# Rework of the output-norm token sums, the mixer's paired head scaling, and the final gain, scale and store stage

A Trainium2 kernel in raw Bass, reviewed for correctness before it was run.

## The reference

~~~python
import jax, jax.numpy as jnp
from jax import lax
import numpy as np
D_MODEL = 2048
BATCH = 1
SEQ = 256
DEPTH = 1
N_META = 16
D_LRU = D_MODEL // 2
N_LRU_HEADS = 16
LRU_BLOCK = D_LRU // N_LRU_HEADS
LRU_CONV_WIDTH = 4
LRU_C = 8.0
D_SCONV = D_MODEL - D_LRU
N_SCONV_GROUPS = 16
SCONV_BLOCK = D_SCONV // N_SCONV_GROUPS
SCONV_WIDTH = 3
D_FF = ((8 * D_MODEL // 3 + 127) // 128) * 128
IN_COLS = 2 * D_LRU + 3 * D_SCONV
EPS = 1e-6
kernel_name = "hymba_lru_shortconv_macaron"
def rmsnorm(x, g):
    xf = x.astype(jnp.float32)
    y = xf * lax.rsqrt(jnp.mean(xf * xf, axis=-1, keepdims=True) + EPS)
    return (y * g.astype(jnp.float32)).astype(x.dtype)
def group_rmsnorm(x, g, n_groups):
    b, t, c = x.shape
    xf = x.astype(jnp.float32).reshape(b, t, n_groups, c // n_groups)
    y = xf * lax.rsqrt(jnp.mean(xf * xf, axis=-1, keepdims=True) + EPS)
    return (y.reshape(b, t, c) * g.astype(jnp.float32)).astype(x.dtype)
def causal_depthwise_conv(x, w):
    k = w.shape[0]
    return lax.conv_general_dilated(
        x, w[:, None, :].astype(x.dtype), window_strides=(1,),
        padding=[(k - 1, 0)], dimension_numbers=("NWC", "WIO", "NWC"),
        feature_group_count=x.shape[-1])
def swiglu(x, w_gate, w_up, w_down):
    return (jax.nn.silu(x @ w_gate) * (x @ w_up)) @ w_down
def rg_lru(x, w_a, b_a, w_x, b_x, lam):
    bn, t, c = x.shape
    xh = x.reshape(bn, t, N_LRU_HEADS, LRU_BLOCK)
    gate_a = jax.nn.sigmoid(jnp.einsum("bthi,hij->bthj", xh, w_a).reshape(bn, t, c) + b_a)
    gate_x = jax.nn.sigmoid(jnp.einsum("bthi,hij->bthj", xh, w_x).reshape(bn, t, c) + b_x)
    log_a = -LRU_C * gate_a.astype(jnp.float32) * jax.nn.softplus(-lam.astype(jnp.float32))
    a = jnp.exp(log_a)
    mult = jnp.sqrt(-jnp.expm1(2.0 * log_a))
    u = mult * (gate_x * x).astype(jnp.float32)
    def combine(left, right):
        a_l, b_l = left
        a_r, b_r = right
        return a_r * a_l, a_r * b_l + b_r
    _, h = lax.associative_scan(combine, (a, u), axis=1)
    return h.astype(x.dtype)
def setup_inputs(seed: int = 0) -> dict:
    key = jax.random.key(seed)
    ks = iter(jax.random.split(key, 40))
    f32 = jnp.float32
    L = DEPTH
    def nrm(shape, fan_in):
        return jax.random.normal(next(ks), shape, f32) * (fan_in ** -0.5)
    def gain(shape):
        return 1.0 + 0.02 * jax.random.normal(next(ks), shape, f32)
    def bias(shape):
        return 0.01 * jax.random.normal(next(ks), shape, f32)
    x = jax.random.normal(next(ks), (BATCH, SEQ, D_MODEL), f32)
    meta_tokens = jax.random.normal(next(ks), (N_META, D_MODEL), f32)
    a_c = jax.random.uniform(next(ks), (L, D_LRU), f32, 0.9, 0.999)
    s = a_c ** (1.0 / LRU_C)
    lru_lambda = jnp.log(s) - jnp.log1p(-s)
    return {
        "x": x,
        "meta_tokens": meta_tokens,
        "ffn1_pre_g": gain((L, D_MODEL)),
        "ffn1_w_gate": nrm((L, D_MODEL, D_FF), D_MODEL),
        "ffn1_w_up": nrm((L, D_MODEL, D_FF), D_MODEL),
        "ffn1_w_down": nrm((L, D_FF, D_MODEL), D_FF),
        "ffn1_post_g": gain((L, D_MODEL)),
        "mix_pre_g": gain((L, D_MODEL)),
        "w_in": nrm((L, D_MODEL, IN_COLS), D_MODEL),
        "lru_conv_w": nrm((L, LRU_CONV_WIDTH, D_LRU), LRU_CONV_WIDTH),
        "lru_conv_b": bias((L, D_LRU)),
        "lru_w_a": nrm((L, N_LRU_HEADS, LRU_BLOCK, LRU_BLOCK), LRU_BLOCK),
        "lru_b_a": bias((L, D_LRU)),
        "lru_w_x": nrm((L, N_LRU_HEADS, LRU_BLOCK, LRU_BLOCK), LRU_BLOCK),
        "lru_b_x": bias((L, D_LRU)),
        "lru_lambda": lru_lambda,
        "sconv_w": nrm((L, SCONV_WIDTH, D_SCONV), SCONV_WIDTH),
        "lru_out_g": gain((L, D_LRU)),
        "sconv_out_g": gain((L, D_SCONV)),
        "w_out": nrm((L, D_MODEL, D_MODEL), D_MODEL),
        "mix_post_g": gain((L, D_MODEL)),
        "ffn2_pre_g": gain((L, D_MODEL)),
        "ffn2_w_gate": nrm((L, D_MODEL, D_FF), D_MODEL),
        "ffn2_w_up": nrm((L, D_MODEL, D_FF), D_MODEL),
        "ffn2_w_down": nrm((L, D_FF, D_MODEL), D_FF),
        "ffn2_post_g": gain((L, D_MODEL)),
    }
def reference(x, meta_tokens, ffn1_pre_g, ffn1_w_gate, ffn1_w_up, ffn1_w_down, ffn1_post_g,
              mix_pre_g, w_in, lru_conv_w, lru_conv_b, lru_w_a, lru_b_a, lru_w_x, lru_b_x,
              lru_lambda, sconv_w, lru_out_g, sconv_out_g, w_out, mix_post_g,
              ffn2_pre_g, ffn2_w_gate, ffn2_w_up, ffn2_w_down, ffn2_post_g):
    bn = x.shape[0]
    meta = jnp.broadcast_to(meta_tokens.astype(x.dtype)[None], (bn, N_META, x.shape[-1]))
    h = jnp.concatenate([meta, x], axis=1)
    splits = [D_LRU, 2 * D_LRU, 2 * D_LRU + D_SCONV, 2 * D_LRU + 2 * D_SCONV]
    for l in range(DEPTH):
        f = swiglu(rmsnorm(h, ffn1_pre_g[l]), ffn1_w_gate[l], ffn1_w_up[l], ffn1_w_down[l])
        h = h + 0.5 * rmsnorm(f, ffn1_post_g[l])
        u = rmsnorm(h, mix_pre_g[l])
        z = u @ w_in[l]
        y_lru, x_lru, b_sc, c_sc, v_sc = jnp.split(z, splits, axis=-1)
        x_lru = causal_depthwise_conv(x_lru, lru_conv_w[l]) + lru_conv_b[l]
        lru_out = rg_lru(x_lru, lru_w_a[l], lru_b_a[l], lru_w_x[l], lru_b_x[l], lru_lambda[l])
        lru_out = lru_out * jax.nn.gelu(y_lru, approximate=True)
        sc_out = b_sc * causal_depthwise_conv(c_sc * v_sc, sconv_w[l])
        mixed = jnp.concatenate([
            group_rmsnorm(lru_out, lru_out_g[l], N_LRU_HEADS),
            group_rmsnorm(sc_out, sconv_out_g[l], N_SCONV_GROUPS)], axis=-1)
        h = h + rmsnorm(mixed @ w_out[l], mix_post_g[l])
        f = swiglu(rmsnorm(h, ffn2_pre_g[l]), ffn2_w_gate[l], ffn2_w_up[l], ffn2_w_down[l])
        h = h + 0.5 * rmsnorm(f, ffn2_post_g[l])
    return h[:, N_META:]
_drawn_inputs = setup_inputs
def setup_inputs(seed=0):
    import zlib
    import numpy as np
    out = dict(_drawn_inputs(seed))
    spreads = {}
    factors = {'ffn1_pre_g': 3.208,
     'ffn1_post_g': 4.467,
     'lru_b_a': 32.358,
     'lru_b_x': 23.774,
     'lru_out_g': 24.857,
     'sconv_out_g': 24.209,
     'mix_post_g': 11.487,
     'ffn2_pre_g': 18.35,
     'ffn2_post_g': 34.022}
    for name, (base, spread) in spreads.items():
        noise = np.random.default_rng([zlib.crc32(name.encode()), seed]).standard_normal(out[name].shape)
        drawn = base * np.exp(spread * noise) if base else spread * noise
        out[name] = __import__('jax').numpy.asarray(drawn.astype(out[name].dtype))
    for name, factor in factors.items():
        out[name] = (out[name] * factor).astype(out[name].dtype)
    return out
~~~

## The kernel before

This version passed the check below.

Parts that the change does not touch are left out, as marked.

~~~python
from contextlib import ExitStack
import concourse.bass as bass
from concourse import mybir
ALU = mybir.AluOpType
ACT = mybir.ActivationFunctionType
AX = mybir.AxisListType
F32 = mybir.dt.float32
F32R = mybir.dt.float32r
P = 128
RING = 4
META, SEQ, D = 16, 256, 2048
T = META + SEQ
KT = D // P
FT = 5504 // P
CHUNKS = (16, 16, FT - 32)
CHUNK0 = (0, 16, 32)
UB = 16
LT = 8
HEAD = 64
EPS = 1e-6
GELU_CUBIC = 0.044715
GELU_SIGMOID = 2.0 * 0.7978845608028654
CV0 = META - 2
def ffn_plan(unit, out, hid):
    plan = []
    for nf in CHUNKS:
# ... lines 27 to 29 left out
        hid += nf
    return plan, unit, out, hid
FFN1, IN_U, IN_O, HID1 = ffn_plan(0, 0, 0)
OUT_U, OUT_O = IN_U + 5 * LT, IN_O + 5 * LT
FFN2, UNITS, OUTPUTS, _ = ffn_plan(OUT_U + KT, OUT_O + KT, HID1)
LAST_DOWN = CHUNKS[2]
SPLIT_AT = 4
WARM_START, WARM_SQUARE, WARM_ROOT = 18, 4, 16
SUM_BLOCK = 14
PIECES = ((0, 2), (2, 4), (4, 8), (8, 12), (12, 16))
VEC = {}
_at = 0
for _name, _n in (("ffn1_pre_g", KT), ("ffn1_post_g", KT), ("mix_pre_g", KT), ("mix_post_g", KT),
                  ("ffn2_pre_g", KT), ("ffn2_post_g", KT), ("lru_conv_w", 4 * LT), ("lru_conv_b", LT),
                  ("lru_b_a", LT), ("lru_b_x", LT), ("lru_lambda", LT), ("sconv_w", 3 * LT),
                  ("lru_out_g", LT), ("sconv_out_g", LT)):
    VEC[_name] = _at
    _at += _n
NVEC = _at
DECAY_POS, DECAY_NEG = NVEC, NVEC + LT
SCRATCH = NVEC + 2 * LT
EPS_COL = SCRATCH + 4 * LT
VCOLS = EPS_COL + 1
def outputs_through(j):
    return -(-UB * (j + 1) // LAST_DOWN)
def hymba_layer_kernel(nc, xt, weights, gates, vectors, out):
    with ExitStack() as ctx:
        at = [16512]
        def sb(name, shape, dt=F32, offset=None):
            size = 4
            for n in shape[1:]:
# ... lines 61 to 65 left out
        def sem(name):
            return ctx.enter_context(nc.semaphore(name))
# ... lines 68 to 88 left out
        mat = [facc_at]
        def over(name, shape):
            size = 4
            for n in shape[1:]:
# ... lines 93 to 99 left out
        y3 = over("y3", [P, SEQ])
        bz = over("bz", [P, SEQ])
        cz = over("cz", [P, T - CV0])
        cv = over("cv", [P, T - CV0])
        decay = over("decay", [P, T])
        inject = over("inject", [P, T])
        o_lru = over("o_lru", [P, SEQ])
        o_sc = over("o_sc", [P, SEQ])
        head_sq = over("head_sq", [P, 2, SEQ])
        assert mat[0] <= facc_at + 4 * KT * T, mat[0] - facc_at
        gx, scan, gy = tu, tg, sq
        bank = [nc.alloc_psum_tensor(f"bank{n}", [P, 512], F32) for n in range(8)]
        GATE_A, GATE_X, HEAD_SUM, TOKEN_SUM = bank[4], bank[5], bank[6], bank[7]
        raw_in = [sem(f"raw_in{n}") for n in range(RING)]
        pair_in = [sem(f"pair_in{n}") for n in range(len(PIECES))]
        pair_hi_done = sem("pair_hi_done")
        pair_lo_done = sem("pair_lo_done")
# ... lines 117 to 157 left out
        act_order = sem("act_order")
        dve_order = sem("dve_order")
        exp_lambda_done = sem("exp_lambda_done")
        lambda_abs_ready = sem("lambda_abs_ready")
        decay_rate_ready = sem("decay_rate_ready")
        eps_set = sem("eps_set")
        out_ready = sem("out_ready")
        stored = sem("stored")
        def col(name, k=0):
            c = (VEC[name] if isinstance(name, str) else name) + k
            return vec[:, bass.ds(c, 1)] if not isinstance(c, int) else vec[:, c:c + 1]
        def psum(o, n):
            return bank[o % RING][:, 0:n]
# ... lines 171 to 176 left out
        def _(sp):
            def load_unit(v, slot):
                sp.dma_start(raw[:, slot], weights[v]).then_inc(raw_in[slot], 16)
            for n, (k0, k1) in enumerate(PIECES):
                part = slice(k0 * P, k1 * P)
                for v in range(2):
                    sp.dma_start(raw[:, v, part], weights[v][:, part]).then_inc(pair_in[n], 16)
            for v in range(2, RING):
                load_unit(v, v)
            loops = (UNITS - RING) // RING
            with sp.Fori(0, loops) as i:
                for j in range(RING):
                    sp.wait_ge(w_lo_done, i * RING + (j + 1))
                    src = weights[bass.ds(i * RING + (RING + j), 1)].rearrange("a p n -> (a p) n")
                    sp.dma_start(raw[:, j], src).then_inc(raw_in[j], 16)
            for v in range(RING + loops * RING, UNITS):
                sp.wait_ge(w_lo_done, v - RING + 1)
                load_unit(v, v % RING)
            for k in range(0, KT, 2):
                sp.wait_ge(out_ready, k // 2 + 1)
                sp.dma_start(out[:, k:k + 2, :], facc[:, k:k + 2, META:T]).then_inc(stored, 16)
            sp.wait_ge(stored, KT // 2 * 16)
        @block.gpsimd
        def _(pool):
            pool.memset(ones[:], 1.0)
            pool.memset(zx[:, 0:3], 0.0)
            pool.memset(gate_diag[:], 0.0)
            pool.memset(head_ones[:], 0.0).then_inc(consts_set, 1)
            pool.wait_ge(consts_set, 1)
            pool.memset(head_ones[0:HEAD, 0:HEAD], 1.0)
            pool.memset(head_ones[HEAD:P, HEAD:P], 1.0).then_inc(consts_set, 1)
            pool.wait_ge(ssum_ready, 3)
            pool.dma_start(gate_w[:], gates).then_inc(gate_w_in, 16)
            pool.wait_ge(gate_w_in, 16)
            for t in range(LT):
                if t:
                    pool.wait_ge(gates_done, t)
                pool.tensor_copy(gate_diag[0:HEAD, :, 0:HEAD], gate_w[0:HEAD, :, t, :])
                pool.tensor_copy(gate_diag[HEAD:P, :, HEAD:P], gate_w[HEAD:P, :, t, :]).then_inc(gate_diag_ready, 1)
        @block.tensor
        def _(pe):
            def three(o, slot, b, mov_hi, mov_lo, first, last):
                hi, lo = w_hi[:, slot, b * P:(b + 1) * P], w_lo[:, slot, b * P:(b + 1) * P]
                acc = psum(o, mov_hi.shape[-1])
# ... lines 221 to 225 left out
            def unit_ready(u, i=0):
                pe.wait_ge(w_lo_done, i * RING + (u + 1))
            def bank_free(o, i=0):
                if not isinstance(i, int) or o >= RING:
                    pe.wait_ge(out_taken, i * RING + (o - RING + 1))
            def unit(u, o, hi, lo, c0, c1, i=0, ready=(), between=None):
                unit_ready(u, i)
                bank_free(o, i)
                for k in range(UB):
                    if k in ready:
                        pe.wait_ge(*ready[k])
                    if between and k == between[0]:
                        between[1]()
                    three(o, u % RING, k, hi[:, k, c0:c1], lo[:, k, c0:c1], k == 0, k == UB - 1)
            def first_four(u, o, hi, lo, cols, ready, order=range(UB), after=None):
                order, together, lag = list(order), 12, 5
                steps = []
# ... lines 243 to 248 left out
                for at, (s, n) in enumerate(steps):
                    k, (c0, c1) = order[n], cols[s]
                    if n == 0:
                        unit_ready(u + s)
                        bank_free(o + s)
                    if s == 0 and k in ready:
                        pe.wait_ge(*ready[k])
                    three(o + s, (u + s) % RING, k, hi[:, k, c0:c1], lo[:, k, c0:c1], n == 0, n == UB - 1)
                    if after and at == after[0]:
                        after[1]()
            def token_sum(count, c0):
                pe.wait_ge(ssum_ready, count)
                pe.matmul(TOKEN_SUM[:, c0:T], ones[:], ssum[:, c0:T], start=True, stop=True).then_inc(token_sum_done, 1)
            def keep_warm(n):
                for _ in range(n):
                    pe.matmul(HEAD_SUM[:, 0:P], ones[:], head_ones[:], start=True, stop=True)
            def operand_tiles(first):
                return {k: (x_lo_done, first + k + 1) for k in range(KT)}
            def ffn(plan, c0, operand, sums):
                n = T - c0
                for c, q in enumerate(plan):
                    u, o, units = q["gu_u"], q["gu_o"], 2 * q["nf"]
                    if c == 0:
                        if u == 0:
                            for g, (k0, k1) in enumerate(PIECES):
                                if k1 < UB:
                                    pe.wait_ge(pair_lo_done, 2 * (g + 1))
                                else:
                                    unit_ready(1)
                                for k in range(k0, k1):
                                    pe.wait_ge(x_lo_done, k + 1)
                                    for v in range(2):
                                        three(v, v, k, x_hi[:, k], x_lo[:, k], k == 0, k == UB - 1)
# ... lines 282 to 301 left out
                    else:
                        for m in range(KT):
                            bank_free(o + m)
                            for k in range(nf):
                                b = m * nf + k
                                if b % UB == 0:
                                    unit_ready(u + b // UB)
                                if m == 0 and k in late:
                                    pe.wait_ge(*late[k])
                                three(o + m, (u + b // UB) % RING, b % UB, hid_hi[:, k, 0:n], hid_lo[:, k, 0:n],
                                      k == 0, k == nf - 1)
                keep_warm(WARM_SQUARE)
                token_sum(sums + 1, c0)
                if plan is FFN1:
                    keep_warm(WARM_ROOT)
            def head_products(t):
                pe.wait_ge(xc_ready, t + 1)
                pe.wait_ge(gate_diag_ready, t + 1)
                pe.matmul(GATE_A[:, 0:T], gate_diag[:, 0, :], xc[:], start=True, stop=True)
                pe.matmul(GATE_X[:, 0:T], gate_diag[:, 1, :], xc[:], start=True, stop=True).then_inc(gates_done, 1)
            def head_sums(t):
                pe.wait_ge(head_sq_done, t + 1)
                pe.matmul(HEAD_SUM[:, :], head_ones[:], head_sq[:].rearrange("p a t -> p (a t)"),
                          start=True, stop=True).then_inc(head_sum_done, 1)
            pe.wait_ge(consts_set, 2)
            keep_warm(WARM_START)
            ffn(FFN1, 0, 0, 1)
            cols = [(0, T), (META, T), (META, T), (CV0, T), (CV0, T)]
            first_four(IN_U, IN_O, x_hi, x_lo, cols, operand_tiles(KT))
            unit(IN_U + 4, IN_O + 4, x_hi, x_lo, *cols[4], between=(SUM_BLOCK, lambda: token_sum(3, 0)))
            for t in range(1, LT):
                u, o = IN_U + 5 * t, IN_O + 5 * t
                for z in range(5):
                    between = (1, lambda: head_products(0)) if t == 1 and z == 1 else None
                    unit(u + z, o + z, x_hi, x_lo, *cols[z], between=between)
                    if z == (3 if t == 1 else 2):
                        head_products(t)
                        head_sums(t - 1)
            order = [*range(LT - 2), *range(LT, 2 * LT - 2), LT - 2, 2 * LT - 2, LT - 1, 2 * LT - 1]
            first_four(OUT_U, OUT_O, hid_hi, hid_lo, [(META, T)] * RING,
                       {0: (mixed_lo_done, LT - 2), LT - 2: (mixed_lo_done, LT - 1), LT - 1: (mixed_lo_done, LT)},
                       order, after=(29, lambda: head_sums(LT - 1)))
            with pe.Fori(0, KT // RING - 1) as i:
                for j in range(RING):
                    unit(OUT_U + RING + j, OUT_O + RING + j, hid_hi, hid_lo, META, T, i)
            keep_warm(WARM_SQUARE)
            token_sum(4, META)
            keep_warm(WARM_ROOT)
            ffn(FFN2, META, 2 * KT, 5)
        @block.scalar
        def _(act):
            links = [0]
            def link(instruction):
                links[0] += 1
                instruction.then_inc(act_order, 1)
                act.wait_ge(act_order, links[0])
            def split_head(v, used, i=0):
                slot = v % RING
                act.wait_ge(raw_in[slot], i * 16 + 16 * (v // RING + (1 if slot > 1 else 0)))
                if used:
                    act.wait_ge(out_done, i * RING + used)
                act.activation(w_hi[:, slot], raw[:, slot], ACT.Copy).then_inc(w_hi_done, 1)
            def root(count, c0):
                act.wait_ge(token_sum_done, count)
                act.activation(rms[:, c0:T], TOKEN_SUM[:, c0:T], ACT.Sqrt, bias=col(EPS_COL),
                               scale=1.0 / D).then_inc(root_done, 1)
            def operand_head(k, gain, c0):
                act.activation(x_hi[:, k, c0:T], h[:, k, c0:T], ACT.Copy, scale=col(gain, k)).then_inc(x_hi_done, 1)
            def square_h(k, c0):
                act.activation(facc[:, k, c0:T], h[:, k, c0:T], ACT.Square).then_inc(h_sq_done, 1)
            def operand_heads(gain, c0, renewed):
                for k in range(KT):
                    act.wait_ge(h_ready, renewed + k + 1)
                    operand_head(k, gain, c0)
                    square_h(k, c0)
            def gate_up(u, o, f, k, n, i=0, last=False):
                split_head(u + RING, o + 1, i)
                act.wait_ge(out_taken, i * RING + (o + 1))
                act.activation(sq[:, 0:n], tg[:, 0:n], ACT.Silu).then_inc(silu_done, 1)
                if last:
                    act.wait_ge(hidden_ready, f + 1)
                    hidden_head(k, n)
                split_head(u + 1 + RING, o + 2, i)
                if not last:
                    act.wait_ge(hidden_ready, i * 2 + (f + 1))
                    hidden_head(k, n)
            def first_two(u, o, f, n, c0, sums, scaled):
                if u == 0:
                    for k in range(KT // 2):
# ... lines 391 to 399 left out
                for k in range(2):
                    act.wait_ge(raw_scaled, scaled + k + 1)
                    act.activation(sq[:, 0:n], tg[:, 0:n], ACT.Silu).then_inc(silu_done, 1)
                    act.wait_ge(hidden_ready, f + k + 1)
                    hidden_head(k, n)
            def hidden_head(k, n):
                act.activation(tile_of(hid_hi, k, 0, n), tu[:, 0:n], ACT.Copy).then_inc(hid_hi_done, 1)
            def square_output(k, c0, o, first, i=0):
                act.wait_ge(out_taken, i * RING + (o + 1))
                act.wait_ge(sq_added, i * RING + (first + 1))
                act.activation(sq[:, c0:T], tile_of(facc, k, c0), ACT.Square).then_inc(sq_done, 1)
            def ffn(plan, c0, squares, sums, scaled):
                n = T - c0
                for c, q in enumerate(plan):
                    u, o, f0, nf = q["gu_u"], q["gu_o"], q["f0"], q["nf"]
                    first = 0
                    if c == 0:
                        first_two(u, o, f0, n, c0, sums, scaled)
# ... lines 418 to 425 left out
                    if nf == UB:
# ... lines 427 to 429 left out
                        if plan is FFN1 and c == 0:
                            act.wait_ge(lambda_abs_ready, 1)
                            act.activation(vec[:, SCRATCH:SCRATCH + LT], vec[:, SCRATCH:SCRATCH + LT], ACT.Exp,
                                           scale=-1.0).then_inc(exp_lambda_done, 1)
                        continue
                    act.preload_act_table(ACT.Sqrt)
                    m = 0
                    for j in range(nf):
                        done = outputs_through(j)
                        while m < done:
                            if m == done - 1 and u + j + RING < UNITS and j < nf - 1:
                                split_head(u + j + RING, o + done)
                            square_output(m, c0, o + m, squares + m)
                            m += 1
                    root(sums + 1, c0)
                    if u + nf - 1 + RING < UNITS:
                        split_head(u + nf - 1 + RING, o + KT)
            act.dma_start(vec[:, 0:NVEC], vectors).then_inc(vec_in, 16)
            for g, (k0, k1) in enumerate(PIECES):
                act.dma_start(h[:, k0:k1, :], xt[:, k0:k1, :]).then_inc(x_in[g], 16)
            act.preload_act_table(ACT.Sqrt)
            act.wait_ge(vec_in, 16)
            for g, (k0, k1) in enumerate(PIECES):
# ... lines 453 to 457 left out
                for v in range(2):
                    act.activation(w_hi[:, v, part], raw[:, v, part], ACT.Copy).then_inc(
                        pair_hi_done if k1 < UB else w_hi_done, 1)
            split_head(2, 0)
            split_head(3, 0)
            act.wait_ge(eps_set, 1)
            ffn(FFN1, 0, 0, 1, 0)
            operand_heads("mix_pre_g", 0, 0)
            def square_lru(t):
                act.wait_ge(lru_out_ready, t + 1)
                act.activation(head_sq[:, 0, :], o_lru[:], ACT.Square).then_inc(head_sq_done, 1)
            def head_root(t):
                act.wait_ge(head_sum_done, t + 1)
                act.activation(head_sq[:].rearrange("p a t -> p (a t)"), HEAD_SUM[:, :], ACT.Sqrt, bias=col(EPS_COL),
                               scale=1.0 / HEAD).then_inc(head_root_done, 1)
            def mixed_heads(t):
                act.wait_ge(mixed_ready, t + 1)
                act.activation(hid_hi[:, t, META:T], o_lru[:], ACT.Copy, scale=col("lru_out_g", t))
                act.activation(hid_hi[:, LT + t, META:T], o_sc[:], ACT.Copy,
                               scale=col("sconv_out_g", t)).then_inc(mixed_hi_done, 1)
            split_head(IN_U + RING, IN_O + 1)
            split_head(IN_U + 1 + RING, IN_O + 2)
            root(3, 0)
            split_head(IN_U + 2 + RING, IN_O + 3)
            def gates(t):
                act.wait_ge(gates_done, t + 1)
# ... lines 484 to 486 left out
                link(act.activation(decay[:], decay[:], ACT.Exp, scale=col(DECAY_NEG, t)))
                act.activation(scan[:], decay[:], ACT.Square).then_inc(decay_ready, 1)
                if t == LT - 1:
                    split_head(IN_U + 5 * t + 3 + RING, IN_O + 5 * t + 4)
# ... lines 491 to 494 left out
            def tap0(t):
                act.activation(xc[:], zx[:, 0:T], ACT.Identity, bias=col("lru_conv_b", t),
                               scale=col("lru_conv_w", t)).then_inc(tap0_done, 1)
            def square_y():
                act.activation(y3[:], yz[:], ACT.Square, scale=GELU_CUBIC ** 0.5).then_inc(y_sq_done, 1)
            def gelu_gate(t):
                act.wait_ge(y3_ready, t + 1)
                act.activation(gy[:, 0:SEQ], y3[:], ACT.Sigmoid, scale=GELU_SIGMOID).then_inc(gelu_gate_done, 1)
            def square_sc(t):
                act.wait_ge(sc_out_ready, t + 1)
                act.activation(head_sq[:, 1, :], o_sc[:], ACT.Square)
            act.wait_ge(raw_scaled, 3)
            tap0(0)
            act.wait_ge(raw_scaled, 4)
            square_y()
            split_head(IN_U + 3 + RING, IN_O + 4)
            split_head(IN_U + 4 + RING, IN_O + 5)
            gelu_gate(0)
# ... lines 513 to 541 left out
                split_head(OUT_U + j + RING, OUT_O + j + 1)
                square_output(j, META, OUT_O + j, KT + j)
            square_output(KT - 1, META, OUT_O + KT - 1, 2 * KT - 1)
            root(4, META)
            split_head(OUT_U + KT - 1 + RING, OUT_O + KT)
            operand_heads("ffn2_pre_g", META, KT)
            ffn(FFN2, META, 2 * KT, 5, 4)
        @block.vector
        def _(dve):
            links = [0]
            def link(instruction):
                links[0] += 1
                instruction.then_inc(dve_order, 1)
                dve.wait_ge(dve_order, links[0])
            def split_rest(v, i=0):
                slot = v % RING
                dve.wait_ge(w_hi_done, i * RING + (v + 1))
                dve.tensor_tensor(w_lo[:, slot], raw[:, slot], w_hi[:, slot].bitcast(F32),
                                  ALU.subtract).then_inc(w_lo_done, 1)
            def operand_rest(k, gain, c0, first):
                dve.wait_ge(x_hi_done, first + k + 1)
                dve.scalar_tensor_tensor(x_lo[:, k, c0:T], h[:, k, c0:T], col(gain, k), x_hi[:, k, c0:T].bitcast(F32),
                                         ALU.mult, ALU.subtract).then_inc(x_lo_done, 1)
            def sum_h_squares(half, c0, first):
                k = half * KT // 2
                into = sq if half else ssum
                dve.wait_ge(h_sq_done, first + k + KT // 2)
                link(dve.tensor_reduce(into[:, c0:T], facc[:, k:k + KT // 2, c0:T].rearrange("p k t -> p t k"), AX.X,
                                       ALU.add))
                if half:
                    dve.tensor_tensor(ssum[:, c0:T], ssum[:, c0:T], sq[:, c0:T], ALU.add).then_inc(ssum_ready, 1)
            def token_rms(count, c0):
                dve.wait_ge(root_done, count)
                link(dve.reciprocal(rms[:, c0:T], rms[:, c0:T]))
            def new_residual(post, pre, c0, lo_first, v):
                for k in range(KT + 1):
                    if k < KT:
                        dve.tensor_tensor(facc[:, k, c0:T], facc[:, k, c0:T], rms[:, c0:T], ALU.mult).then_inc(
                            facc_scaled, 1)
                    if k:
                        dve.wait_ge(facc_scaled, lo_first - KT + k)
                        dve.scalar_tensor_tensor(h[:, k - 1, c0:T], facc[:, k - 1, c0:T], col(post, k - 1),
                                                 h[:, k - 1, c0:T], ALU.mult, ALU.add).then_inc(h_ready, 1)
                    if k > 1:
                        operand_rest(k - 2, pre, c0, lo_first)
                    if k == SPLIT_AT:
                        split_rest(v)
                operand_rest(KT - 1, pre, c0, lo_first)
            def take_raw(o, buf):
                dve.wait_ge(out_done, o + 1)
                dve.tensor_copy(buf, psum(o, buf.shape[-1])).then_inc(out_taken, 1)
            def add_square(count, c0, last=False, i=0):
                dve.wait_ge(sq_done, i * RING + (count + 1))
                dve.tensor_tensor(ssum[:, c0:T], ssum[:, c0:T], sq[:, c0:T], ALU.add).then_inc(
                    ssum_ready if last else sq_added, 1)
            def clear_sum(c0):
                dve.memset(ssum[:, c0:T], 0.0).then_inc(sq_added, 1)
            def hidden_rest(f, k, n, i=0):
                dve.wait_ge(hid_hi_done, i * 2 + (f + 1))
                dve.tensor_tensor(tile_of(hid_lo, k, 0, n), tu[:, 0:n], tile_of(hid_hi, k, 0, n).bitcast(F32),
                                  ALU.subtract).then_inc(hid_lo_done, 1)
            def gate_up(u, o, f, k, n, i=0, last=False):
                c0 = T - n
                dve.wait_ge(out_done, i * RING + (o + 1))
                dve.tensor_tensor(tg[:, 0:n], psum(o, n), rms[:, c0:T], ALU.mult).then_inc(out_taken, 1)
                split_rest(u + RING, i)
                dve.wait_ge(out_done, i * RING + (o + 2))
                dve.wait_ge(w_lo_done, i * RING + (u + RING + 1))
                dve.tensor_tensor(tu[:, 0:n], psum(o + 1, n), rms[:, c0:T], ALU.mult).then_inc(out_taken, 1)
                dve.wait_ge(out_taken, i * RING + (o + 2))
                dve.wait_ge(silu_done, i * 2 + (f + 1))
                dve.tensor_tensor(tu[:, 0:n], tu[:, 0:n], sq[:, 0:n], ALU.mult).then_inc(hidden_ready, 1)
                if last:
                    hidden_rest(f, k, n)
                split_rest(u + 1 + RING, i)
                if not last:
                    hidden_rest(f, k, n, i)
            def first_two(u, o, f, n, sums, h_squares):
                c0 = T - n
                gates, ups = (tg[:, 0:n], facc[:, 0, 0:n]), (tu[:, 0:n], facc[:, 1, 0:n])
# ... lines 622 to 632 left out
                for k in range(2):
                    dve.tensor_tensor(tg[:, 0:n], gates[k], rms[:, c0:T], ALU.mult).then_inc(raw_scaled, 1)
                    if k:
                        dve.wait_ge(hid_lo_done, f + k)
                    link(dve.tensor_tensor(tu[:, 0:n], ups[k], rms[:, c0:T], ALU.mult))
                    dve.wait_ge(silu_done, f + k + 1)
                    dve.tensor_tensor(tu[:, 0:n], tu[:, 0:n], sq[:, 0:n], ALU.mult).then_inc(hidden_ready, 1)
                    if k == 0:
                        split_rest(u + 3 + RING)
                    hidden_rest(f + k, k, n)
            def ffn(plan, c0, squares, sums):
                n = T - c0
                for c, q in enumerate(plan):
# ... lines 646 to 658 left out
                    def down(m, at, i=0):
# ... lines 660 to 663 left out
                        else:
                            dve.tensor_tensor(f, psum(at, n), f, ALU.add).then_inc(out_taken, 1)
                    if nf == UB:
                        with dve.Fori(0, KT // RING) as i:
# ... lines 668 to 674 left out
                    for j in range(nf):
                        done = outputs_through(j)
                        while m < done:
                            down(m, o + m)
                            if m == 0:
                                clear_sum(c0)
                            if m == done - 1 and u + j + RING < UNITS and j < nf - 1:
                                split_rest(u + j + RING)
                            add_square(squares + m, c0, last=m == KT - 1)
                            m += 1
            lam = vec[:, VEC["lru_lambda"]:VEC["lru_lambda"] + LT]
            e, s, s2, poly = (vec[:, SCRATCH + n * LT:SCRATCH + (n + 1) * LT] for n in range(4))
            rate, minus = vec[:, DECAY_POS:DECAY_POS + LT], vec[:, DECAY_NEG:DECAY_NEG + LT]
            def small_vectors():
                for name in ("ffn1_post_g", "ffn2_post_g"):
# ... lines 690 to 692 left out
                link(dve.tensor_scalar(rate, lam, 0.0, None, ALU.max))
                dve.tensor_tensor(e, rate, minus, ALU.add).then_inc(lambda_abs_ready, 1)
            def decay_rates():
                dve.wait_ge(exp_lambda_done, 1)
# ... lines 697 to 706 left out
                link(dve.tensor_scalar(rate, poly, 8.0, None, ALU.mult))
                dve.tensor_scalar(minus, poly, -8.0, None, ALU.mult).then_inc(decay_rate_ready, 1)
            dve.memset(col(EPS_COL), EPS).then_inc(eps_set, 1)
            for g, (k0, k1) in enumerate(PIECES):
                for k in range(k0, k1):
                    operand_rest(k, "ffn1_pre_g", 0, 0)
                part = slice(k0 * P, k1 * P)
                for v in range(2):
# ... lines 715 to 718 left out
                    dve.tensor_tensor(w_lo[:, v, part], raw[:, v, part], w_hi[:, v, part].bitcast(F32),
                                      ALU.subtract).then_inc(pair_lo_done if k1 < UB else w_lo_done, 1)
            split_rest(2)
            split_rest(3)
# ... lines 723 to 734 left out
                        link(tap)
                tap.then_inc(xc_ready, 1)
            def recurrence(t):
                dve.wait_ge(inject_ready, t + 1)
                link(dve.tensor_tensor(gx[:], gx[:], inject[:], ALU.mult))
                link(dve.tensor_tensor_scan(scan[:], decay[:], gx[:], 0.0, ALU.mult, ALU.add))
                dve.tensor_tensor(o_lru[:], scan[:, META:T], gy[:, 0:SEQ], ALU.mult).then_inc(lru_out_ready, 1)
            def normed(t):
                dve.wait_ge(head_root_done, t + 1)
                link(dve.reciprocal(head_sq[:], head_sq[:]))
                dve.tensor_tensor(o_lru[:], o_lru[:], head_sq[:, 0, :], ALU.mult)
                dve.tensor_tensor(o_sc[:], o_sc[:], head_sq[:, 1, :], ALU.mult).then_inc(mixed_ready, 1)
            def mixed_rests(t):
                dve.wait_ge(mixed_hi_done, t + 1)
                dve.scalar_tensor_tensor(hid_lo[:, t, META:T], o_lru[:], col("lru_out_g", t),
                                         hid_hi[:, t, META:T].bitcast(F32), ALU.mult, ALU.subtract)
                dve.scalar_tensor_tensor(hid_lo[:, LT + t, META:T], o_sc[:], col("sconv_out_g", t),
                                         hid_hi[:, LT + t, META:T].bitcast(F32), ALU.mult,
                                         ALU.subtract).then_inc(mixed_lo_done, 1)
            def gelu_argument(t):
                dve.wait_ge(y_sq_done, t + 1)
                dve.scalar_tensor_tensor(y3[:], y3[:], 1.0, yz[:], ALU.add, ALU.mult).then_inc(y3_ready, 1)
            def gated(t):
                dve.wait_ge(gelu_gate_done, t + 1)
# ... lines 759 to 763 left out
            def take_v(t):
                o = IN_O + 5 * t
                dve.wait_ge(out_done, o + 5)
                dve.wait_ge(out_taken, o + 4)
                dve.tensor_tensor(cv[:], psum(o + 4, T - CV0), cz[:], ALU.mult).then_inc(out_taken, 1)
            def short_convolution(t):
                dve.wait_ge(out_taken, IN_O + 5 * t + 5)
                if t:
                    dve.wait_ge(mixed_lo_done, t)
                link(dve.tensor_scalar(o_sc[:], cv[:, 0:SEQ], col("sconv_w", t), None, ALU.mult))
                for w in (1, 2):
                    link(dve.scalar_tensor_tensor(o_sc[:], cv[:, w:w + SEQ], col("sconv_w", w * LT + t), o_sc[:],
                                                  ALU.mult, ALU.add))
                dve.tensor_tensor(o_sc[:], o_sc[:], bz[:], ALU.mult).then_inc(sc_out_ready, 1)
            rms_sq = ssum
            take_raw(IN_O, zx[:, 3:3 + T])
            split_rest(IN_U + RING)
            sum_h_squares(0, 0, KT)
            take_raw(IN_O + 1, yz[:])
            sum_h_squares(1, 0, KT)
            split_rest(IN_U + 1 + RING)
            token_rms(3, 0)
            take_raw(IN_O + 2, bz[:])
            dve.wait_ge(out_taken, IN_O + 2)
            dve.tensor_tensor(zx[:, 3:3 + T], zx[:, 3:3 + T], rms[:], ALU.mult).then_inc(raw_scaled, 1)
            dve.tensor_tensor(yz[:], yz[:], rms[:, META:T], ALU.mult).then_inc(raw_scaled, 1)
            link(dve.tensor_tensor(rms_sq[:], rms[:], rms[:], ALU.mult))
            taps(0)
            gelu_argument(0)
            split_rest(IN_U + 2 + RING)
            take_raw(IN_O + 3, cz[:])
            dve.wait_ge(out_taken, IN_O + 4)
            dve.tensor_tensor(bz[:], bz[:], rms[:, META:T], ALU.mult)
            link(dve.tensor_tensor(cz[:], cz[:], rms_sq[:, CV0:T], ALU.mult))
# ... lines 798 to 827 left out
            def out_tile(m, j, i=0):
                at = OUT_O + j
                dve.wait_ge(out_done, i * RING + (at + 1))
                dve.tensor_copy(tile_of(facc, m, META), psum(at, SEQ)).then_inc(out_taken, 1)
            dve.wait_ge(out_taken, OUT_O)
            clear_sum(META)
# ... lines 834 to 837 left out
                    add_square(KT + j, META, i=i)
            for j in range(KT - RING, KT - 1):
                out_tile(j, j)
                split_rest(OUT_U + j + RING)
                add_square(KT + j, META)
            out_tile(KT - 1, KT - 1)
            add_square(2 * KT - 1, META, last=True)
            token_rms(4, META)
            new_residual("mix_post_g", "ffn2_pre_g", META, 2 * KT, OUT_U + KT + 3)
            ffn(FFN2, META, 2 * KT, 5)
            token_rms(6, META)
            for g in range(4):
                f = facc[:, 4 * g:4 * g + 4, META:T]
                r = rms[:, META:T].rearrange("p (a t) -> p a t", a=1).to_broadcast([P, 4, SEQ])
                link(dve.tensor_tensor(f, f, r, ALU.mult))
                for k in range(4 * g, 4 * g + 4):
                    last = dve.scalar_tensor_tensor(facc[:, k, META:T], facc[:, k, META:T], col("ffn2_post_g", k),
                                                    h[:, k, META:T], ALU.mult, ALU.add)
                    if k % 2:
                        last.then_inc(out_ready, 1)
def _tiles(v, n):
    return v.reshape(-1, n, P).transpose(2, 0, 1).reshape(P, -1)
def _by_output(w):
    n = w.shape[1] // P
    return w.reshape(-1, P, n, P).transpose(2, 1, 0, 3).reshape(n, P, -1)
def _ffn_units(np, gate, up, down):
# ... lines 864 to 870 left out
def kernel(**inputs):
# ... lines 872 to 888 left out
    ins = [nc.dram_tensor(k, v.shape, mybir.dt.from_np(v.dtype), kind="ExternalInput").ap() for k, v in arrays.items()]
    out = nc.dram_tensor("out", (P, KT, SEQ), F32, kind="ExternalOutput").ap()
# ... lines 891 to 894 left out
~~~

## The change

The change shortens the serial tails of the three output RMS norms. TensorE sums the last tile's squares straight from `sq` by accumulating a second matmul into TOKEN_SUM, so the final VectorE add disappears. ScalarE applies `ffn2_post_g` to each finished FFN2 tile while later tiles are still being computed, which leaves VectorE one multiply by the reciprocal RMS and one residual add per group in `RESULT`, pipelined with the stores. The two mixer outputs share one buffer so that one multiply normalises both, and for one more head tile the head products move behind the fourth unit.

~~~diff
--- before.py
+++ after.py
@@ -33,9 +33,10 @@
 OUT_U, OUT_O = IN_U + 5 * LT, IN_O + 5 * LT
 FFN2, UNITS, OUTPUTS, _ = ffn_plan(OUT_U + KT, OUT_O + KT, HID1)
 LAST_DOWN = CHUNKS[2]
 SPLIT_AT = 4
-WARM_START, WARM_SQUARE, WARM_ROOT = 18, 4, 16
+WARM_START, WARM_SQUARE, WARM_ROOT = 18, 1, 16
+RESULT = ((0, 4), (4, 8), (8, 12), (12, 14), (14, 16))
 SUM_BLOCK = 14
 PIECES = ((0, 2), (2, 4), (4, 8), (8, 12), (12, 16))
 VEC = {}
 _at = 0
@@ -102,12 +103,12 @@
         cz = over("cz", [P, T - CV0])
         cv = over("cv", [P, T - CV0])
         decay = over("decay", [P, T])
         inject = over("inject", [P, T])
-        o_lru = over("o_lru", [P, SEQ])
-        o_sc = over("o_sc", [P, SEQ])
+        o_both = over("o_both", [P, 2, SEQ])
         head_sq = over("head_sq", [P, 2, SEQ])
         assert mat[0] <= facc_at + 4 * KT * T, mat[0] - facc_at
+        o_lru, o_sc = o_both[:, 0, :], o_both[:, 1, :]
         gx, scan, gy = tu, tg, sq
         bank = [nc.alloc_psum_tensor(f"bank{n}", [P, 512], F32) for n in range(8)]
         GATE_A, GATE_X, HEAD_SUM, TOKEN_SUM = bank[4], bank[5], bank[6], bank[7]
         raw_in = [sem(f"raw_in{n}") for n in range(RING)]
@@ -160,8 +161,10 @@
         exp_lambda_done = sem("exp_lambda_done")
         lambda_abs_ready = sem("lambda_abs_ready")
         decay_rate_ready = sem("decay_rate_ready")
         eps_set = sem("eps_set")
+        out_gained = sem("out_gained")
+        out_scaled = sem("out_scaled")
         out_ready = sem("out_ready")
         stored = sem("stored")
         def col(name, k=0):
             c = (VEC[name] if isinstance(name, str) else name) + k
@@ -191,12 +194,12 @@
                     sp.dma_start(raw[:, j], src).then_inc(raw_in[j], 16)
             for v in range(RING + loops * RING, UNITS):
                 sp.wait_ge(w_lo_done, v - RING + 1)
                 load_unit(v, v % RING)
-            for k in range(0, KT, 2):
-                sp.wait_ge(out_ready, k // 2 + 1)
-                sp.dma_start(out[:, k:k + 2, :], facc[:, k:k + 2, META:T]).then_inc(stored, 16)
-            sp.wait_ge(stored, KT // 2 * 16)
+            for g, (k0, k1) in enumerate(RESULT):
+                sp.wait_ge(out_ready, g + 1)
+                sp.dma_start(out[:, k0:k1, :], facc[:, k0:k1, META:T]).then_inc(stored, 16)
+            sp.wait_ge(stored, len(RESULT) * 16)
         @block.gpsimd
         def _(pool):
             pool.memset(ones[:], 1.0)
             pool.memset(zx[:, 0:3], 0.0)
@@ -204,9 +207,9 @@
             pool.memset(head_ones[:], 0.0).then_inc(consts_set, 1)
             pool.wait_ge(consts_set, 1)
             pool.memset(head_ones[0:HEAD, 0:HEAD], 1.0)
             pool.memset(head_ones[HEAD:P, HEAD:P], 1.0).then_inc(consts_set, 1)
-            pool.wait_ge(ssum_ready, 3)
+            pool.wait_ge(ssum_ready, 2)
             pool.dma_start(gate_w[:], gates).then_inc(gate_w_in, 16)
             pool.wait_ge(gate_w_in, 16)
             for t in range(LT):
                 if t:
@@ -255,17 +258,24 @@
                         pe.wait_ge(*ready[k])
                     three(o + s, (u + s) % RING, k, hi[:, k, c0:c1], lo[:, k, c0:c1], n == 0, n == UB - 1)
                     if after and at == after[0]:
                         after[1]()
+            def output_token_sum(c0, squares):
+                keep_warm(WARM_SQUARE)
+                pe.wait_ge(sq_added, squares)
+                pe.matmul(TOKEN_SUM[:, c0:T], ones[:], ssum[:, c0:T], start=True, stop=False)
+                keep_warm(WARM_SQUARE)
+                pe.wait_ge(sq_done, squares)
+                pe.matmul(TOKEN_SUM[:, c0:T], ones[:], sq[:, c0:T], start=False, stop=True).then_inc(token_sum_done, 1)
             def token_sum(count, c0):
                 pe.wait_ge(ssum_ready, count)
                 pe.matmul(TOKEN_SUM[:, c0:T], ones[:], ssum[:, c0:T], start=True, stop=True).then_inc(token_sum_done, 1)
             def keep_warm(n):
                 for _ in range(n):
                     pe.matmul(HEAD_SUM[:, 0:P], ones[:], head_ones[:], start=True, stop=True)
             def operand_tiles(first):
                 return {k: (x_lo_done, first + k + 1) for k in range(KT)}
-            def ffn(plan, c0, operand, sums):
+            def ffn(plan, c0, operand, sums, squares):
                 n = T - c0
                 for c, q in enumerate(plan):
                     u, o, units = q["gu_u"], q["gu_o"], 2 * q["nf"]
                     if c == 0:
@@ -309,10 +319,9 @@
                                 if m == 0 and k in late:
                                     pe.wait_ge(*late[k])
                                 three(o + m, (u + b // UB) % RING, b % UB, hid_hi[:, k, 0:n], hid_lo[:, k, 0:n],
                                       k == 0, k == nf - 1)
-                keep_warm(WARM_SQUARE)
-                token_sum(sums + 1, c0)
+                output_token_sum(c0, squares + KT)
                 if plan is FFN1:
                     keep_warm(WARM_ROOT)
             def head_products(t):
                 pe.wait_ge(xc_ready, t + 1)
@@ -324,18 +333,18 @@
                 pe.matmul(HEAD_SUM[:, :], head_ones[:], head_sq[:].rearrange("p a t -> p (a t)"),
                           start=True, stop=True).then_inc(head_sum_done, 1)
             pe.wait_ge(consts_set, 2)
             keep_warm(WARM_START)
-            ffn(FFN1, 0, 0, 1)
+            ffn(FFN1, 0, 0, 1, 0)
             cols = [(0, T), (META, T), (META, T), (CV0, T), (CV0, T)]
             first_four(IN_U, IN_O, x_hi, x_lo, cols, operand_tiles(KT))
-            unit(IN_U + 4, IN_O + 4, x_hi, x_lo, *cols[4], between=(SUM_BLOCK, lambda: token_sum(3, 0)))
+            unit(IN_U + 4, IN_O + 4, x_hi, x_lo, *cols[4], between=(SUM_BLOCK, lambda: token_sum(2, 0)))
             for t in range(1, LT):
                 u, o = IN_U + 5 * t, IN_O + 5 * t
                 for z in range(5):
                     between = (1, lambda: head_products(0)) if t == 1 and z == 1 else None
                     unit(u + z, o + z, x_hi, x_lo, *cols[z], between=between)
-                    if z == (3 if t == 1 else 2):
+                    if z == (3 if t < 3 else 2):
                         head_products(t)
                         head_sums(t - 1)
             order = [*range(LT - 2), *range(LT, 2 * LT - 2), LT - 2, 2 * LT - 2, LT - 1, 2 * LT - 1]
             first_four(OUT_U, OUT_O, hid_hi, hid_lo, [(META, T)] * RING,
@@ -343,12 +352,11 @@
                        order, after=(29, lambda: head_sums(LT - 1)))
             with pe.Fori(0, KT // RING - 1) as i:
                 for j in range(RING):
                     unit(OUT_U + RING + j, OUT_O + RING + j, hid_hi, hid_lo, META, T, i)
-            keep_warm(WARM_SQUARE)
-            token_sum(4, META)
+            output_token_sum(META, 2 * KT)
             keep_warm(WARM_ROOT)
-            ffn(FFN2, META, 2 * KT, 5)
+            ffn(FFN2, META, 2 * KT, 3, 2 * KT)
         @block.scalar
         def _(act):
             links = [0]
             def link(instruction):
@@ -407,9 +415,12 @@
             def square_output(k, c0, o, first, i=0):
                 act.wait_ge(out_taken, i * RING + (o + 1))
                 act.wait_ge(sq_added, i * RING + (first + 1))
                 act.activation(sq[:, c0:T], tile_of(facc, k, c0), ACT.Square).then_inc(sq_done, 1)
-            def ffn(plan, c0, squares, sums, scaled):
+            def gain_output(gain, k, c0, first):
+                act.wait_ge(sq_done, first + 1)
+                act.activation(facc[:, k, c0:T], facc[:, k, c0:T], ACT.Copy, scale=col(gain, k)).then_inc(out_gained, 1)
+            def ffn(plan, c0, squares, sums, scaled, gain=None):
                 n = T - c0
                 for c, q in enumerate(plan):
                     u, o, f0, nf = q["gu_u"], q["gu_o"], q["f0"], q["nf"]
                     first = 0
@@ -439,10 +450,14 @@
                         while m < done:
                             if m == done - 1 and u + j + RING < UNITS and j < nf - 1:
                                 split_head(u + j + RING, o + done)
                             square_output(m, c0, o + m, squares + m)
+                            if gain and m < KT - 1:
+                                gain_output(gain, m, c0, squares + m)
                             m += 1
                     root(sums + 1, c0)
+                    if gain:
+                        gain_output(gain, KT - 1, c0, squares + KT - 1)
                     if u + nf - 1 + RING < UNITS:
                         split_head(u + nf - 1 + RING, o + KT)
             act.dma_start(vec[:, 0:NVEC], vectors).then_inc(vec_in, 16)
             for g, (k0, k1) in enumerate(PIECES):
@@ -464,17 +479,17 @@
             ffn(FFN1, 0, 0, 1, 0)
             operand_heads("mix_pre_g", 0, 0)
             def square_lru(t):
                 act.wait_ge(lru_out_ready, t + 1)
-                act.activation(head_sq[:, 0, :], o_lru[:], ACT.Square).then_inc(head_sq_done, 1)
+                act.activation(head_sq[:, 0, :], o_lru, ACT.Square).then_inc(head_sq_done, 1)
             def head_root(t):
                 act.wait_ge(head_sum_done, t + 1)
                 act.activation(head_sq[:].rearrange("p a t -> p (a t)"), HEAD_SUM[:, :], ACT.Sqrt, bias=col(EPS_COL),
                                scale=1.0 / HEAD).then_inc(head_root_done, 1)
             def mixed_heads(t):
                 act.wait_ge(mixed_ready, t + 1)
-                act.activation(hid_hi[:, t, META:T], o_lru[:], ACT.Copy, scale=col("lru_out_g", t))
-                act.activation(hid_hi[:, LT + t, META:T], o_sc[:], ACT.Copy,
+                act.activation(hid_hi[:, t, META:T], o_lru, ACT.Copy, scale=col("lru_out_g", t))
+                act.activation(hid_hi[:, LT + t, META:T], o_sc, ACT.Copy,
                                scale=col("sconv_out_g", t)).then_inc(mixed_hi_done, 1)
             split_head(IN_U + RING, IN_O + 1)
             split_head(IN_U + 1 + RING, IN_O + 2)
             root(3, 0)
@@ -501,9 +516,9 @@
                 act.wait_ge(y3_ready, t + 1)
                 act.activation(gy[:, 0:SEQ], y3[:], ACT.Sigmoid, scale=GELU_SIGMOID).then_inc(gelu_gate_done, 1)
             def square_sc(t):
                 act.wait_ge(sc_out_ready, t + 1)
-                act.activation(head_sq[:, 1, :], o_sc[:], ACT.Square)
+                act.activation(head_sq[:, 1, :], o_sc, ACT.Square)
             act.wait_ge(raw_scaled, 3)
             tap0(0)
             act.wait_ge(raw_scaled, 4)
             square_y()
@@ -544,9 +559,9 @@
             square_output(KT - 1, META, OUT_O + KT - 1, 2 * KT - 1)
             root(4, META)
             split_head(OUT_U + KT - 1 + RING, OUT_O + KT)
             operand_heads("ffn2_pre_g", META, KT)
-            ffn(FFN2, META, 2 * KT, 5, 4)
+            ffn(FFN2, META, 2 * KT, 5, 4, "ffn2_post_g")
         @block.vector
         def _(dve):
             links = [0]
             def link(instruction):
@@ -589,12 +604,11 @@
                 operand_rest(KT - 1, pre, c0, lo_first)
             def take_raw(o, buf):
                 dve.wait_ge(out_done, o + 1)
                 dve.tensor_copy(buf, psum(o, buf.shape[-1])).then_inc(out_taken, 1)
-            def add_square(count, c0, last=False, i=0):
+            def add_square(count, c0, i=0):
                 dve.wait_ge(sq_done, i * RING + (count + 1))
-                dve.tensor_tensor(ssum[:, c0:T], ssum[:, c0:T], sq[:, c0:T], ALU.add).then_inc(
-                    ssum_ready if last else sq_added, 1)
+                dve.tensor_tensor(ssum[:, c0:T], ssum[:, c0:T], sq[:, c0:T], ALU.add).then_inc(sq_added, 1)
             def clear_sum(c0):
                 dve.memset(ssum[:, c0:T], 0.0).then_inc(sq_added, 1)
             def hidden_rest(f, k, n, i=0):
                 dve.wait_ge(hid_hi_done, i * 2 + (f + 1))
@@ -679,9 +693,10 @@
                             if m == 0:
                                 clear_sum(c0)
                             if m == done - 1 and u + j + RING < UNITS and j < nf - 1:
                                 split_rest(u + j + RING)
-                            add_square(squares + m, c0, last=m == KT - 1)
+                            if m < KT - 1:
+                                add_square(squares + m, c0)
                             m += 1
             lam = vec[:, VEC["lru_lambda"]:VEC["lru_lambda"] + LT]
             e, s, s2, poly = (vec[:, SCRATCH + n * LT:SCRATCH + (n + 1) * LT] for n in range(4))
             rate, minus = vec[:, DECAY_POS:DECAY_POS + LT], vec[:, DECAY_NEG:DECAY_NEG + LT]
@@ -737,19 +752,18 @@
             def recurrence(t):
                 dve.wait_ge(inject_ready, t + 1)
                 link(dve.tensor_tensor(gx[:], gx[:], inject[:], ALU.mult))
                 link(dve.tensor_tensor_scan(scan[:], decay[:], gx[:], 0.0, ALU.mult, ALU.add))
-                dve.tensor_tensor(o_lru[:], scan[:, META:T], gy[:, 0:SEQ], ALU.mult).then_inc(lru_out_ready, 1)
+                dve.tensor_tensor(o_lru, scan[:, META:T], gy[:, 0:SEQ], ALU.mult).then_inc(lru_out_ready, 1)
             def normed(t):
                 dve.wait_ge(head_root_done, t + 1)
                 link(dve.reciprocal(head_sq[:], head_sq[:]))
-                dve.tensor_tensor(o_lru[:], o_lru[:], head_sq[:, 0, :], ALU.mult)
-                dve.tensor_tensor(o_sc[:], o_sc[:], head_sq[:, 1, :], ALU.mult).then_inc(mixed_ready, 1)
+                dve.tensor_tensor(o_both[:], o_both[:], head_sq[:], ALU.mult).then_inc(mixed_ready, 1)
             def mixed_rests(t):
                 dve.wait_ge(mixed_hi_done, t + 1)
-                dve.scalar_tensor_tensor(hid_lo[:, t, META:T], o_lru[:], col("lru_out_g", t),
+                dve.scalar_tensor_tensor(hid_lo[:, t, META:T], o_lru, col("lru_out_g", t),
                                          hid_hi[:, t, META:T].bitcast(F32), ALU.mult, ALU.subtract)
-                dve.scalar_tensor_tensor(hid_lo[:, LT + t, META:T], o_sc[:], col("sconv_out_g", t),
+                dve.scalar_tensor_tensor(hid_lo[:, LT + t, META:T], o_sc, col("sconv_out_g", t),
                                          hid_hi[:, LT + t, META:T].bitcast(F32), ALU.mult,
                                          ALU.subtract).then_inc(mixed_lo_done, 1)
             def gelu_argument(t):
                 dve.wait_ge(y_sq_done, t + 1)
@@ -769,13 +783,13 @@
             def short_convolution(t):
                 dve.wait_ge(out_taken, IN_O + 5 * t + 5)
                 if t:
                     dve.wait_ge(mixed_lo_done, t)
-                link(dve.tensor_scalar(o_sc[:], cv[:, 0:SEQ], col("sconv_w", t), None, ALU.mult))
+                link(dve.tensor_scalar(o_sc, cv[:, 0:SEQ], col("sconv_w", t), None, ALU.mult))
                 for w in (1, 2):
-                    link(dve.scalar_tensor_tensor(o_sc[:], cv[:, w:w + SEQ], col("sconv_w", w * LT + t), o_sc[:],
+                    link(dve.scalar_tensor_tensor(o_sc, cv[:, w:w + SEQ], col("sconv_w", w * LT + t), o_sc,
                                                   ALU.mult, ALU.add))
-                dve.tensor_tensor(o_sc[:], o_sc[:], bz[:], ALU.mult).then_inc(sc_out_ready, 1)
+                dve.tensor_tensor(o_sc, o_sc, bz[:], ALU.mult).then_inc(sc_out_ready, 1)
             rms_sq = ssum
             take_raw(IN_O, zx[:, 3:3 + T])
             split_rest(IN_U + RING)
             sum_h_squares(0, 0, KT)
@@ -840,22 +854,24 @@
                 out_tile(j, j)
                 split_rest(OUT_U + j + RING)
                 add_square(KT + j, META)
             out_tile(KT - 1, KT - 1)
-            add_square(2 * KT - 1, META, last=True)
             token_rms(4, META)
             new_residual("mix_post_g", "ffn2_pre_g", META, 2 * KT, OUT_U + KT + 3)
             ffn(FFN2, META, 2 * KT, 5)
             token_rms(6, META)
-            for g in range(4):
-                f = facc[:, 4 * g:4 * g + 4, META:T]
-                r = rms[:, META:T].rearrange("p (a t) -> p a t", a=1).to_broadcast([P, 4, SEQ])
-                link(dve.tensor_tensor(f, f, r, ALU.mult))
-                for k in range(4 * g, 4 * g + 4):
-                    last = dve.scalar_tensor_tensor(facc[:, k, META:T], facc[:, k, META:T], col("ffn2_post_g", k),
-                                                    h[:, k, META:T], ALU.mult, ALU.add)
-                    if k % 2:
-                        last.then_inc(out_ready, 1)
+            for g in range(len(RESULT) + 1):
+                if g < len(RESULT):
+                    k0, k1 = RESULT[g]
+                    dve.wait_ge(out_gained, k1)
+                    r = rms[:, META:T].rearrange("p (a t) -> p a t", a=1).to_broadcast([P, k1 - k0, SEQ])
+                    dve.tensor_tensor(facc[:, k0:k1, META:T], facc[:, k0:k1, META:T], r, ALU.mult).then_inc(
+                        out_scaled, 1)
+                if g:
+                    k0, k1 = RESULT[g - 1]
+                    dve.wait_ge(out_scaled, g)
+                    dve.tensor_tensor(facc[:, k0:k1, META:T], facc[:, k0:k1, META:T], h[:, k0:k1, META:T],
+                                      ALU.add).then_inc(out_ready, 1)
 def _tiles(v, n):
     return v.reshape(-1, n, P).transpose(2, 0, 1).reshape(P, -1)
 def _by_output(w):
     n = w.shape[1] // P
~~~

## The check

The check is the build for the chip, then a run in the instruction-level simulator with its race detector on. The run must end, and the outputs must be finite and agree with the reference within bounds. The ways it can end:

A. it passes
B. a data race: two accesses to the same memory (SBUF, PSUM or DRAM) that nothing orders, a PSUM bank conflict among them
C. a semaphore race: a wait that different increments can meet, or an increment or clear that is not ordered with a wait and can change what the wait sees
D. deadlock or hang: instructions wait on each other for ever, whether the build finds the cycle, the simulator stops, or the run times out
E. NaN or inf turns up in an output or on the way
F. wrong values: finite, but they differ from the reference by more than the check allows
G. a read of memory that was never written or still holds another tile's data, or an access out of bounds
H. the build refuses the kernel: no space, an operand or instruction that the hardware rules do not allow, or a check of the builder such as low-precision accumulation
I. the chip stops the program with an error

## The review, before the run

**`sq` and `ssum` in `output_token_sum`.** This is the riskiest part, because TensorE now reads `sq` directly.
- `sq_added` gets one increment from `clear_sum` and 15 from `add_square` per phase. After three phases that is 16, 32 and 48.
- `sq_done` gets 16 per phase.
- TensorE waits for `squares + KT` = 16 in FFN1, `2 * KT` = 32 after the output projection, and 48 in FFN2. All are met exactly, and each semaphore has one incrementing engine.
- ScalarE's next instruction after the last square is `root`, which waits on `token_sum_done`, so ScalarE cannot overwrite `sq` early.
- VectorE's next writes to `ssum` or `sq` (`sum_h_squares`, `clear_sum`) come after `token_rms`, which waits on `root_done`. Both matmul reads are complete by then.

**TOKEN_SUM accumulation.** The group is `start=True, stop=False`, then `start=False, stop=True`, over the same columns. The `keep_warm` matmul between them starts a group in HEAD_SUM, which is bank 6. TOKEN_SUM is bank 7, so its written bits survive; the Trainium skill's PSUM page limits that clearing to the bank being written. The earlier ScalarE read of TOKEN_SUM is ordered through `root_done`, VectorE and `sq_added`.

**Renumbered counts.** Only the pre-norm sums now raise `ssum_ready`: FFN1 pre is 1, mixer pre is 2, FFN2 pre is 3.
- TensorE passes `sums` 1 and 3 to `ffn`, and the mixer uses `token_sum(2, 0)`.
- GpSimd waits for 2, the same event as the old 3, so `gate_w` is still loaded after the squares in `facc` are consumed.
- `token_sum_done` still counts 1 to 6, so ScalarE's and VectorE's unchanged `sums` arguments remain right.

**`gain_output`.** It overwrites `facc[:, k]` in place.
- The square of the same tile has read it by then: `act.wait_ge(sq_done, first + 1)`. The final down-projection add precedes that through `out_taken`.
- Squares therefore use ungained values, as the norm requires.
- Tile 15 is gained after `root`; VectorE waits `out_gained >= k1`, reaching 16 in total.
- `ffn2_post_g` is scaled in `vec` by `small_vectors` long before. Later VectorE increments that ScalarE waits on order that write.
- `ACT.Copy` with a column scale is already used in `operand_head`.

**Final loop.**
- `out_scaled` reaches 5, and the add for group g-1 waits for `g`.
- `out_ready` reaches 5, and SP waits `g + 1` before each store.
- `stored` reaches 5 × 16 = 80, the awaited value.
- `RESULT` covers tiles 0 to 15 with no gap. Widths 4 and 2 match the broadcast `k1 - k0`.
- The algebra is f·g·(1/rms) + h, as before.

**Merged buffer.** `o_both` has the bytes of the two old tiles, so the overlay total is unchanged. Plane 0 pairs with `head_sq[:, 0]` and plane 1 with `head_sq[:, 1]`. One increment of `mixed_ready` covers both planes before ScalarE reads them.

**TensorE order at t = 2.** This deserves the least trust, since the ScalarE and VectorE loop bodies are only partly shown.
- Unit (2, 3) now precedes `head_products(2)` and `head_sums(1)`. It needs `out_taken >= IN_O + 10`, which is `take_v(1)`, and the split of unit `IN_U + 13`, the slot freed by unit (1, 4).
- `take_v(1)` must precede `short_convolution(1)`, whose output feeds `head_sums(1)`. VectorE therefore runs it before any wait on that sum.
- Splits run in unit order. The slot of (1, 4) is free a whole three units before the old product position, so splitting it after `gates(2)` would already have stalled TensorE. t = 1 already uses this position.
- No cycle appears.

**Types and shapes.** `sq`, like `ssum`, is used by VectorE without a bitcast, so it is plain fp32 and a valid operand beside `ones`. `sq[:, c0:T]` is fully written by the last square. All VectorE operands start at partition 0. `add_square` loses `last`, and the visible call in the loop passes `i=i` by name.

**Numerics.** Only the order of one addition and of the gain multiply changes, in fp32.

Chances: A 90%, B 3%, C 1%, D 3%, E 0.5%, F 1%, G 0.5%, H 0.9%, I 0.1%.

Forecast: A

## The result

The version passed the check.

## Why

The version passed, so the review's orderings are tested only as a whole. No earlier try and no run with a part left out is shown. Every "would have" below follows from the code and was not run.

**TensorE reading `sq` and `ssum`.**
- Per phase `sq_added` gains 16: one from `clear_sum` and fifteen from `add_square`, which both FFNs now call under `if m < KT - 1:`, while the mixer's sixteenth call is deleted. `sq_done` also gains 16.
- `pe.wait_ge(sq_added, squares)` and `pe.wait_ge(sq_done, squares)` get 16, 32 and 48. The first releases TensorE after the fifteenth add, the second after the last square.
- A first wait one lower would let the first matmul read `ssum` while the fifteenth add still writes it, a race.
- Afterwards ScalarE's `root` waits on `token_sum_done`, and VectorE's `token_rms` waits on `root_done`. Neither engine can rewrite `sq` or `ssum` before both matmuls have finished reading.

**Two matmuls into TOKEN_SUM.**
- The group opens with `start=True, stop=False` and closes with `start=False, stop=True`. `keep_warm` runs between them with `start=True`.
- The Trainium skill, page "PSUM — Partial Sum Buffer", says that a first matmul clears written-bits over its own bank. `keep_warm` targets `HEAD_SUM`, which is `bank[6]`; TOKEN_SUM is `bank[7]`.
- Warming in TOKEN_SUM's bank would have lost the sum of fifteen tiles: the warming matmul overwrites the columns it writes, and the second matmul overwrites the other columns, whose bits the warming matmul cleared. On the chip the result would be finite, wrong values.

**Renumbered `ssum_ready`.**
- Only the pre-norm sums raise it now, so it ends at 3. The waits are 1, 2 and 3, from `sums` of 1, `token_sum(2, 0)` and `sums` of 3. GpSimd's `pool.wait_ge(ssum_ready, 2)` is the same event as the old 3.
- Had GpSimd kept 3, `gate_w` would have waited for the FFN2 sum. That sum needs the mixer, which needs `gate_diag_ready` from GpSimd: a deadlock.
- `token_sum_done` still counts 1 to 6, so the `root` and `token_rms` numbers rightly stayed.

**Gain in place.**
- `gain_output` overwrites a tile that `square_output` has just read. `act.wait_ge(sq_done, first + 1)` orders the two.
- Squaring after the gain would have put the gain inside the norm, giving wrong values.
- VectorE's `dve.wait_ge(out_gained, k1)` reaches 16 in the last group, which includes tile 15, gained after `root`.

**Result groups.**
- `dve.wait_ge(out_scaled, g)` holds the add of group g - 1 until its multiply has completed.
- `out_ready` reaches 5 and `stored` reaches 80, as SP expects.

**Head products at t = 2.**
- Unit (2, 3) waits for `out_taken` at `IN_O + 10`, which is `take_v(1)`, and for the split of unit `IN_U + 13`.
- The run ended, so neither waits on `gates(2)` or on later work. The printed lines alone do not show this, because the ScalarE and VectorE loop bodies are left out.

The run does not settle which of these waits is strictly necessary, nor whether any change saved time.

## On a chip

The Trainium skill, page "ScalarE: Activation LUTs", reports up to 58 ULP measured on [1,2) for the chip's own square root, inside a looser budget. No chip run and no timing is shown, so the shorter tail that the change aims at is not measured.

## The review in hindsight

The forecast was right. The deciding step was counting both semaphores across all three phases, "After three phases that is 16, 32 and 48", and then following `token_sum_done` and `root_done` to show that neither `sq` nor `ssum` is rewritten early. Placing `keep_warm` in bank 6 and TOKEN_SUM in bank 7 closed the accumulation question.

One step is weaker than it reads. For t = 2 the review argued that splitting unit `IN_U + 13` after `gates(2)` "would already have stalled TensorE". A stall is only lost time: in the old order, with `head_products(2)` issued before unit (2, 3), such a split would still have completed. In the new order it would deadlock. The argument therefore made the safe order likely without proving it. The review did mark this place as deserving the least trust and gave D a small chance, and the lines that would settle it are left out above.

The review names VectorE's next writers of `ssum` after an output sum, and that is what its argument needs. The later write through `rms_sq = ssum` is not among them and is harmless, since it follows `token_rms(3, 0)`.

## What to carry to other kernels

When a semaphore loses some of its increments, list every wait on it in every engine and recount each against the same event; here TensorE and GpSimd both had to move while the `token_sum_done` numbers had to stay. When an accumulation group is split with other matmuls between its parts, check that those matmuls start no group in the same PSUM bank. When work moves earlier in one engine's order, look for a wait in another engine that now sits behind it: an order that used to cost only time can become a cycle.
